# A change to a kernel

A Trainium2 kernel in raw Bass. Each change is traced through the code before it is run; then its result is given, and at the end why.

## The inputs

From the reference program:

~~~python
D_MODEL = 1024
BATCH = 1
SEQ = 1024
DEPTH = 1
DEC_BATCH = 8
DEC_SEQ = 1
PAST_LEN = 256
PAGE_SIZE = 128
N_HEADS = 8
HEAD_DIM = 64
V_DIM = 2 * HEAD_DIM
QK_WIDTH = N_HEADS * 2 * HEAD_DIM
ATTN_WIDTH = N_HEADS * V_DIM
ROPE_THETA = 10000.0
Q_BLOCK = 128
POOL_WINDOWS = (2, 4, 8, 16)
POOL_GROUPS = len(POOL_WINDOWS)
POOL_GROUP_DIM = 128
POOL_WIDTH = POOL_GROUPS * POOL_GROUP_DIM
POOL_OUT_DIM = D_MODEL // POOL_GROUPS
POOL_BUF = max(POOL_WINDOWS) - 1
N_BRANCHES = 2
IN_COLS = 2 * QK_WIDTH + ATTN_WIDTH + POOL_WIDTH + N_BRANCHES * D_MODEL
N_GROUPS = 4
EXPERTS_PER_GROUP = 4
N_EXPERTS = N_GROUPS * EXPERTS_PER_GROUP
TOP_K_IN_GROUP = 2
EXPERT_FF = D_MODEL // 4
LN_EPS = 1e-5
SUBLN_EPS = 1e-5
N_MOD = 6
kernel_name = "hybrid_pool_diffattn_hmoe_decode_step"
~~~

The reference program's inputs, by name, type and shape:

~~~text
x_prompt: float32 [1, 1024, 1024]
x_sample: float32 [8, 1, 1024]
cache_k: float32 [1, 20, 128, 8, 2, 64]
cache_v: float32 [1, 20, 128, 8, 128]
state_pool: float32 [1, 8, 15, 512]
page_table: int32 [8, 2]
c_prompt: float32 [1, 1024]
c_sample: float32 [8, 1024]
w_ada: float32 [1, 1024, 6144]
b_ada: float32 [1, 6144]
w_in: float32 [1, 1024, 5632]
lambda_q1: float32 [1, 64]
lambda_k1: float32 [1, 64]
lambda_q2: float32 [1, 64]
lambda_k2: float32 [1, 64]
subln_g: float32 [1, 128]
w_pool: float32 [1, 4, 128, 256]
pool_scale: float32 [1, 1024]
w_out: float32 [1, 1024, 1024]
ln1_g: float32 [1, 1024]
ln1_b: float32 [1, 1024]
w_group: float32 [1, 1024, 4]
b_group: float32 [1, 4]
w_router: float32 [1, 1024, 16]
b_router: float32 [1, 16]
w_e_gate: float32 [1, 16, 1024, 256]
w_e_up: float32 [1, 16, 1024, 256]
w_e_down: float32 [1, 16, 256, 1024]
ln2_g: float32 [1, 1024]
ln2_b: float32 [1, 1024]
~~~

## The kernel

This version passes the check below. Parts that the changes do not touch are left out, as marked.

~~~python
from contextlib import ExitStack
import numpy as np
import concourse.bass as bass
from concourse import mybir
F32 = mybir.dt.float32
F32R = mybir.dt.float32r
BF16 = mybir.dt.bfloat16
I32 = mybir.dt.int32
U32 = mybir.dt.uint32
ALU = mybir.AluOpType
ACT = mybir.ActivationFunctionType
AX = mybir.AxisListType
P = 128
D = 1024
KC = D // P
SEQ = 1024
NS = 8
T = SEQ + NS
PIECE = T // 3
NT = SEQ // P
H = 8
# ... lines 22 to 30 left out
NE = NG * EPG
FF = 256
ALPHA = 2.0 ** 0.25
LAM_INIT = 0.2
EPS = 1e-5
NMOD = 6
SLOT_TILES = (2 * T + NE * (P - 1)) // P
SLOTS = SLOT_TILES * P
# ... lines 39 to 77 left out
    def __init__(self, sem, per, first=0):
        self.sem, self.per, self.first = sem, per, first
# ... lines 80 to 83 left out
class Chain:
    def __init__(self, eng, sem):
        self.eng, self.sem, self.base, self.n = eng, sem, 0, 0
    def __call__(self, ins):
        self.n += 1
        ins.then_inc(self.sem, 1)
        self.eng.wait_ge(self.sem, self.base + self.n)
    def loop(self, start, end, per):
        chain = self
        class _Loop:
            def __enter__(self):
                self.before = chain.n
                self.cm = chain.eng.Fori(start, end)
                i = self.cm.__enter__()
                chain.base = (i - start) * per if start else i * per
                return i
            def __exit__(self, *a):
                r = self.cm.__exit__(*a)
                used = chain.n - self.before
                assert used == per or a[0], ("chained instructions in a turn", used)
                chain.base, chain.n = 0, self.before + per * (end - start)
                return r
        return _Loop()
# ... lines 107 to 109 left out
def _build(nc, ctx, I, O):
    def sb(name, shape, dt):
        return ctx.enter_context(nc.sbuf_tensor(name, shape, dt))
    def sem(name):
        return ctx.enter_context(nc.semaphore(name))
# ... lines 115 to 127 left out
        def take(self, n, *dims):
            a = self.t[:, self.at:self.at + n]
            self.at += n
            assert self.at <= self.size, (self.at, self.size)
            if len(dims) == 2:
                a = a.rearrange("p (a b) -> p a b", a=dims[0])
            if len(dims) == 3:
                a = a.rearrange("p (a b c) -> p a b c", a=dims[0], b=dims[1])
            return a
# ... lines 137 to 143 left out
    PB = ctx.enter_context(nc.psum_tensor("PB", [P, 512], F32))
# ... lines 145 to 164 left out
    stat = smp.take(12, 2, 6)
    mv = smp.take(2)
    rstd1 = smp.take(1)
    pt = sb("pt", [1, 16], I32)
    mod_d = dram("mod_d", [9, NMOD * D])
# ... lines 170 to 174 left out
    y_d = dram("y_d", [SLOTS, D])
    x_p = I["x_prompt"].rearrange("b s d -> (b s) d")
    x_s = I["x_sample"].rearrange("b s d -> (b s) d")
    w_in = I["w_in"][0].rearrange("(k p) n -> p k n", p=P)
    w_ada = I["w_ada"][0].rearrange("(k p) n -> p k n", p=P)
    y_p = O[0].rearrange("b s d -> (b s) d")
    y_s = O[1].rearrange("b s d -> (b s) d")
# ... lines 182 to 185 left out
    ck = I["cache_k"][0].rearrange("n p h m d -> n p h (m d)")
    cv = I["cache_v"][0]
    stage_done = sem("stage_done")
    def stage_end(eng, n):
        eng.sem_inc(stage_done, 1)
        eng.wait_ge(stage_done, 5 * (n + 1))
# ... lines 192 to 198 stand in the diff
    crow = f.take(D)
    modrow = [crow[:, 256 * b:256 * b + 256] for b in range(3)]
    badab = [f.take(256) for _ in range(3)]
    sTc = f.take(72, 8, 9)
    AW = 256
    adaw = [f.take(KC * AW, KC, AW) for _ in range(3)]
# ... lines 205 to 209 left out
    hT = [r.take(KC * T, KC, T) for _ in range(2)]
    whl = [[r.take(KC * P, KC, P) for _ in range(2)] for _ in range(2)]
# ... lines 212 to 252 left out
    pool_split, pool_ready, pool_out = sem("pool_split"), sem("pool_ready"), sem("pool_out")
    pool_st = [sem(f"pool_st{i}") for i in range(2)]
# ... lines 255 to 257 left out
    pooled_done = sem("pooled_done")
# ... lines 259 to 288 left out
    def ev(name, per, first=0):
        return Event(sem(name), per, first)
# ... lines 291 to 302 left out
    k_landed, v_landed = sem("kpages_landed"), sem("vpages_landed")
    poolc_landed = sem("poolc_landed")
    mg_st = sem("merged_stored")
    kout_st, vout_st, kvs_st = sem("kout_stored"), sem("vout_stored"), sem("kvs_stored")
    qzero = sem("qzero")
    f = Pool_(F, NF)
    wo32 = f.take(4096, 4, D)
    mt32 = [f.take(D, KC, P) for _ in range(2)]
    x3 = [f.take(D) for _ in range(2)]
    y3 = f.take(D)
    x1t = [f.take(D) for _ in range(2)]
    h2t = [f.take(D) for _ in range(2)]
    h2T = f.take(D, KC, P)
    g1b, sc2b, sh2b, l1g, l1b = [f.take(D) for _ in range(5)]
    r3 = Pool_(R, NR)
    wo = [r3.take(KC * D, KC, D) for _ in range(2)]
    mhl = [[r3.take(D, KC, P) for _ in range(2)] for _ in range(2)]
# ... lines 320 to 326 stand in the diff
    wout_ready, wout_used = sem("wout_ready"), sem("wout_used")
    var_done, std_done = sem("var_done"), sem("std_done")
    h2_done = sem("h2_done")
    x1_st, h2_st = [sem(f"x1_st{i}") for i in range(2)], [sem(f"h2_st{i}") for i in range(2)]
    h2T_ready, h2T_copied, rl_ready, rl_used = sem("h2T_ready"), sem("h2T_copied"), sem("rl_ready"), sem("rl_used")
    x1_ready = sem("x1_ready")
    w1c, w2c = sb("w1c", [P, 9], F32), sb("w2c", [P, 9], F32)
    slot = [sb(f"slot{i}", [P, 9], U32) for i in range(2)]
    toku = sb("toku", [P, 9], U32)
# ... lines 336 to 342 stand in the diff
    base = f.take(17)
    tef = f.take(32 * 16, 32, 16)
    te32 = f.take(32)
    pref = f.take(160, 10, 16)
    tokz = f.take(32)
# ... lines 348 to 364 left out
    gu = [[r4.take(KC * 512, KC, 512) for _ in range(2)] for _ in range(2)]
    dn = [[r4.take(2 * D, 2, D) for _ in range(2)] for _ in range(2)]
    hg = [[r4.take(D, KC, P) for _ in range(2)] for _ in range(2)]
# ... lines 368 to 370 left out
    xg_landed = [sem(f"xg_landed{i}") for i in range(2)]
# ... lines 372 to 374 left out
    g_hi, g_lo, u_lo, dn_hi, dn_lo = sem("g_hi"), sem("g_lo"), sem("u_lo"), sem("dn_hi"), sem("dn_lo")
    gu_used, dn_used = sem("gu_used"), sem("dn_used")
    silu_ok, av_done, avT_ready, avT_hi, avT_lo = sem("silu_ok"), sem("av_done"), sem("avT_ready"), sem("avT_hi"), sem("avT_lo")
    y_copied = sem("y_copied")
# ... lines 379 to 392 stand in the diff
    def landed_value(h, c):
        if c % 2 == 0:
            return h * 48 + 16 * (2 + c // 2 + 1)
# ... lines 396 to 399 left out
    def _(sp):
        with nc.allow_non_contiguous_dma(reason="small tables by feature"):
            sp.dma_start(cst[:, :], I["cst"]).then_inc(ld_c, 16)
            sp.dma_start(crow[0:1, :], I["c_prompt"]).then_inc(ld_c, 16)
            sp.dma_start(crow[1:9, :], I["c_sample"]).then_inc(ld_c, 16)
            for n in range(NADA):
# ... lines 406 to 409 left out
                sp.dma_start(badab[b][0:9, 0:AW], I["b_ada"][:, n * AW:(n + 1) * AW].to_broadcast([9, AW])).then_inc(ld_ada[b], 16)
                if n < NT:
                    sp.dma_start(xr[:, n, :], x_p[n * P:(n + 1) * P, :]).then_inc(ld_x, 16)
                if n == NT:
                    sp.dma_start(xr[0:NS, NT, :], x_s).then_inc(ld_x, 16)
                    sp.dma_start(cossin, I["rope"]).then_inc(ld_small, 16)
                    sp.dma_start(sublng, I["subln_g"][0].rearrange("(p o) -> p o", o=1)).then_inc(ld_small, 16)
                    sp.dma_start(pscale, I["pool_scale"][0].rearrange("(k p) -> p k", p=P)).then_inc(ld_small, 16)
                    sp.dma_start(pt[:, :], I["page_table"].rearrange("b j -> (b j)").rearrange("(o n) -> o n", o=1)).then_inc(ld_small, 16)
                    for m, name in enumerate(("lambda_q1", "lambda_k1", "lambda_q2", "lambda_k2")):
                        sp.dma_start(lamv[:, m, :], I[name].to_broadcast([P, 64])).then_inc(ld_small, 16)
            sp.wait_ge(ld_small, 16 * 8)
            stage_end(sp, 0)
            def chunk(h, c):
                before = -1 if c == 0 else c - 2 if c > 1 else -2
                w_lo.wait(sp, h, before)
                w_hi.wait(sp, h, before)
                col = h * P + COLS[c]
                sp.dma_start(wraw2[c % 2], w_in[:, :, bass.ds(col, P)]).then_inc(w_landed[c % 2], 16)
            def wchunk(col, b, landed):
                sp.dma_start(wraw[b], w_in[:, :, bass.ds(col, P)]).then_inc(w_landed[b], 16)
            sp.dma_start(stt[0:120, :], I["state_pool"][0].rearrange("b r c -> (b r) c")).then_inc(ld_pool, 16)
            for g in range(4):
# ... lines 433 to 436 left out
                if g == 1:
                    sp.dma_start(wp32, I["w_pool"][0].rearrange("g p n -> p g n")).then_inc(wp_landed, 16)
            sp.dma_start(O[7][0, :, 0:BUF - 1, :], I["state_pool"][0, :, 1:BUF, :]).then_inc(state_st, 16)
            chunk(0, 0)
            chunk(0, 1)
            for b in range(2):
                sp.wait_ge(pool_st[b], 16 * 4)
# ... lines 444 to 446 left out
            def pages(h, table, landed):
                apart(sp)
                for n in range(16):
                    page = sp.value_load(pt[0:1, n:n + 1], min_val=0, max_val=N_PHYS - 1)
                    sp.dma_start(KV[:, n, :], table[bass.ds(page, 1), :, bass.ds(h, 1), :]
                                 .rearrange("a p h d -> (a p) (h d)")).then_inc(landed, 16)
            def step(h, nxt, first):
# ... lines 454 to 460 left out
                if not first:
                    sp.wait_ge(mg_st, h * 16)
                sp.dma_start(poolc, pool_d[bass.ds(h, 1), :, :].rearrange("a p n -> (a p) n")).then_inc(poolc_landed, 16)
                sT_done.wait(sp, h, 0)
                pages(h, cv, v_landed)
# ... lines 466 to 471 left out
            with sp.Fori(1, H - 1) as h:
                step(h, True, False)
            step(H - 1, False, False)
# ... lines 475 to 507 stand in the diff
            for b in range(2):
                sp.wait_ge(x1_st[b], 16 * (5 if b == 0 else 4))
                sp.wait_ge(h2_st[b], 16 * (5 if b == 0 else 4))
            sp.wait_ge(tok_st, 16 * 18)
            stage_end(sp, 3)
            def experts(n, b, later):
                if later is not None:
                    sp.wait_ge(xg_landed[b], later)
                    apart(sp)
                e = sp.value_load(te[0:1, bass.ds(n, 1)], min_val=0, max_val=NE - 1)
                sp.dma_start(idx[b][:, :], tok_d[bass.ds(n * P, P), :]).then_inc(idx_landed[b], 16)
                if later is not None:
                    sp.wait_ge(g_hi, n * 4 - 4)
                    sp.wait_ge(g_lo, n * 2 - 2)
                sp.dma_start(raw_g[b], I["w_e_gate"][0, bass.ds(e, 1)].rearrange("a (k p) n -> p (a k) n", p=P)).then_inc(e_landed[b], 16)
                if later is not None:
                    sp.wait_ge(u_lo, n * 2 - 2)
                sp.dma_start(raw_u[b], I["w_e_up"][0, bass.ds(e, 1)].rearrange("a (k p) n -> p (a k) n", p=P)).then_inc(e_landed[b], 16)
# ... lines 526 to 528 left out
                sp.dma_start(raw_d[b], I["w_e_down"][0, bass.ds(e, 1)].rearrange("a (k p) n -> p (a k) n", p=P)).then_inc(d_landed[b], 16)
# ... lines 530 to 534 left out
            for b in range(2):
                sp.wait_ge(y_st[b], 16 * (SLOT_TILES // 2 + 1))
            stage_end(sp, 4)
            sp.dma_start(g2b, mod_d[0:1, 5 * D:6 * D].to_broadcast([P, D])).then_inc(tab5, 16)
            sp.dma_start(l2g, I["ln2_g"].to_broadcast([P, D])).then_inc(tab5, 16)
            sp.dma_start(l2b, I["ln2_b"].to_broadcast([P, D])).then_inc(tab5, 16)
            for t in range(NT + 1):
                rows = P if t < NT else NS
                if t >= 2:
                    sp.wait_ge(m5_used, t - 1)
                sp.dma_start(x5[t % 2][0:rows, :], x1_d[t * P:t * P + rows, :]).then_inc(x5_landed[t % 2], 16)
            sp.wait_ge(m5_used, NT)
            sp.dma_start(g2b[0:NS, :], mod_d[1:9, 5 * D:6 * D]).then_inc(tab5, 16)
            sp.wait_ge(out_st[0], ST5 + 16 * 5)
            sp.wait_ge(out_st[1], ST5 + 16 * 4)
    @block.tensor
    def _(pe):
# ... lines 552 to 629 left out
        def proj(h, n, first=False):
# ... lines 631 to 705 left out
        def step(h, nxt, first):
# ... lines 707 to 718 left out
            for i in range(8):
# ... lines 720 to 753 left out
                if i == 6:
                    w8_done.wait(pe, h, 0)
                    wt_lo.wait(pe, h, 4)
                    pe.wait_ge(v_landed, (h + 1) * 256)
# ... lines 758 to 780 left out
                kv_rows(0, n - 9)
        step(0, True, True)
        with pe.Fori(1, H - 1) as h:
# ... lines 784 to 826 stand in the diff
        stage_end(pe, 3)
        def turn_rows(n, b, landed, later):
            pe.wait_ge(xg_landed[b], landed)
            if later:
                pe.wait_ge(hg_lo, 2 * n)
            for k in range(KC):
# ... lines 833 to 836 left out
        def gate_up(n, b, later):
            pe.wait_ge(hg_hi, n * 2 + 2)
            pe.wait_ge(hg_lo, n * 2 + 2)
            if later:
# ... lines 841 to 867 left out
        def tile4(n, b, landed, before, more=True):
# ... lines 869 to 887 left out
    def _(act):
        A = Chain(act, a_chain)
# ... lines 890 to 892 left out
        def act_(out, in_, func=ACT.Copy, **kw):
            return nc.scalar.activation(out, in_, func, **kw)
# ... lines 895 to 899 left out
        for n in range(NADA):
            act.wait_ge(ada_row, n + 1)
            act.dma_start(mod_d[:, n * AW:(n + 1) * AW], modrow[n % 3][0:9, 0:AW]).then_inc(ada_st[n % 3], 16)
# ... lines 903 to 918 left out
        def pooling(g):
# ... lines 920 to 928 left out
            if g:
                act.wait_ge(pool_ready, 6 * g)
# ... lines 931 to 968 left out
        def take(h, n, first=False):
            if not first:
                if n == 0:
                    qk_lo.wait(act, h, -1)
                if n == 3:
                    kt_ready.wait(act, h, -1)
            piece_ready.wait(act, h, n)
            bank = Sb[n % 4] if first else PB
            cols = slice((n % 3) * PIECE, (n % 3 + 1) * PIECE)
            if n < 6:
                dst = (q32, k32)[n // 3][:, cols]
                sig(act_(dst, bank[:, 0:PIECE]), piece_copied, h, n)
                if n:
                    piece_rope.wait(act, h, n - 1)
                for g, src in enumerate((1, 0, 3, 2)):
                    last = act_(swp[32 * g:32 * g + 32, :], dst[32 * src:32 * src + 32, :])
                sig(last, swap_done, h, n)
            elif n < 9:
                sig(act_(v32[:, cols], bank[:, 0:PIECE]), piece_copied, h, n)
            else:
                sig(act_(gate[(n - 9) // 3][:, cols], bank[:, 0:PIECE], ACT.Sigmoid), piece_copied, h, n)
        def rows(h, n, first=False):
# ... lines 991 to 995 left out
            if n < 4:
                dst = (kout, vt32)[n // 2]
# ... lines 998 to 1036 left out
        def step(h, nxt, first):
# ... lines 1038 to 1093 left out
            act.dma_start(mg_d[bass.ds(h, 1), :, :].rearrange("a p n -> (a p) n"), poolc).then_inc(mg_st, 16)
# ... lines 1095 to 1108 left out
        n_a = A.n
        step(0, True, True)
        with A.loop(1, H - 1, A.n - n_a) as h:
            step(h, True, False)
        step(H - 1, False, False)
        act.wait_ge(kout_st, 16 * H)
# ... lines 1115 to 1133 stand in the diff
            if not (isinstance(n, int) and n == 0):
# ... lines 1135 to 1151 stand in the diff
        act_(r9[2], r9[3], ACT.Exp).then_inc(route_exp_done, 1)
        act.wait_ge(route_exp_done, 2)
        act.wait_ge(h2T_copied, 9)
        stage_end(act, 3)
        def gate_up_hi(n, b, landed):
            act.wait_ge(e_landed[b], landed)
# ... lines 1158 to 1161 left out
        def silu4(n, b, later):
            act.wait_ge(gu_used, n + 1)
            if later:
                act.wait_ge(av_done, n)
            act_(silu, Sb[b][:, 0:FF], ACT.Silu).then_inc(silu_ok, 1)
        def rows_out(n, b, st):
# ... lines 1168 to 1172 left out
            act.dma_start(y_d[bass.ds(n * P, P), :], yv[b]).then_inc(y_st[b], 16)
        def act_hi(n, later):
# ... lines 1175 to 1177 left out
            act_(aT[0], PB[:, 0:FF].rearrange("p (a b) -> p a b", a=2)).then_inc(avT_hi, 1)
# ... lines 1179 to 1182 left out
        def down_hi(n, b, landed, later):
            act.wait_ge(d_landed[b], landed)
# ... lines 1185 to 1188 left out
        def tile4(n, b, i, before, more=True):
# ... lines 1190 to 1197 left out
            silu4(n, b, before >= 1)
            down_hi(n, b, i * 16 + 16, before >= 2)
        for b in range(2):
            act.sem_inc(y_st[b], 16)
# ... lines 1202 to 1205 left out
        with act.Fori(1, SLOT_TILES // 2 - 1) as i:
            for b in range(2):
                tile4(i * 2 + b, b, i, 2)
        tile4(SLOT_TILES - 2, 0, SLOT_TILES // 2 - 1, 2)
        tile4(SLOT_TILES - 1, 1, SLOT_TILES // 2 - 1, 2, more=False)
        act_hi(SLOT_TILES - 1, True)
# ... lines 1212 to 1223 stand in the diff
        TT, TS, STT = nc.vector.tensor_tensor, nc.vector.tensor_scalar, nc.vector.scalar_tensor_tensor
        def sig(ins, event, h, k):
            ins.then_inc(event.sem, 1)
            event.wait(dve, h, k)
        def mark(ins, semaphore, value):
            ins.then_inc(semaphore, 1)
            dve.wait_ge(semaphore, value)
        def rsum(out, in_):
            return nc.vector.tensor_reduce(out, in_, AX.X, ALU.add)
# ... lines 1233 to 1282 left out
        for g, win in enumerate(WIN):
# ... lines 1284 to 1286 left out
            for l in range(g + 1):
                w, dst = 1 << l, (sA, sB)[l % 2]
# ... lines 1289 to 1301 left out
        def rope(h, n):
            cols = slice((n % 3) * PIECE, (n % 3 + 1) * PIECE)
            dst = (q32, k32)[n // 3][:, cols]
# ... lines 1305 to 1346 left out
        def page_products(h):
            qbc_ready.wait(dve, h, 0)
            dve.wait_ge(k_landed, (h + 1) * 256)
# ... lines 1350 to 1376 left out
        def merge_gates(h):
# ... lines 1378 to 1380 left out
            dve.wait_ge(poolc_landed, (h + 1) * 16)
# ... lines 1382 to 1427 left out
        n_v = V.n
        step(0, True)
        with V.loop(1, H - 1, V.n - n_v) as h:
# ... lines 1431 to 1500 stand in the diff
        def first_max(values, m, scratch, hot):
            V(rmax(m, values))
            V(TT(scratch, values, bc(m, 4), ALU.is_equal))
# ... lines 1504 to 1506 left out
        gl = rlv[:, :, 0:4]
        first_max(gl, r9[0], rt36[0], oh_g)
        mark(TT(rt36[1], gl, bc(r9[0], 4), ALU.subtract), route_exp, 1)
        hg44 = oh_g.rearrange("p t (g o) -> p t g o", o=1).to_broadcast([P, 9, 4, 4])
        M14 = M1.rearrange("p t (g e) -> p t g e", g=4)
        M24 = M2.rearrange("p t (g e) -> p t g e", g=4)
        for t in range(9):
            V(TT(M14[:, t], rlv[:, t, 4:20].rearrange("p (g e) -> p g e", g=4), hg44[:, t], ALU.mult))
        V(rsum(esel, M1.rearrange("p t (g e) -> p t e g", g=4)))
        first_max(esel, r9[2], oh2, oh1)
        V(STT(out=esel, in0=oh1, scalar=-BIG, in1=esel, op0=ALU.mult, op1=ALU.add))
# ... lines 1518 to 1554 left out
        def gate_lo(n, b):
            for q in range(2):
                k = slice(4 * q, 4 * q + 4)
                dve.wait_ge(g_hi, n * 4 + (2 * q + 1))
                TT(gu[b][1][:, k, 0:FF], raw_g[b][:, k, :], gu[b][0][:, k, 0:FF].bitcast(F32), ALU.subtract).then_inc(g_lo, 1)
# ... lines 1560 to 1564 left out
        def act_lo(n):
            dve.wait_ge(avT_hi, n + 1)
            TT(aT[1], PB[:, 0:FF].rearrange("p (a b) -> p a b", a=2), aT[0].bitcast(F32), ALU.subtract).then_inc(avT_lo, 1)
        def rows_lo(n, b):
            for q in range(2):
                dve.wait_ge(hg_hi, n * 2 + (q + 1))
                TT(hg[b][1][:, 4 * q:4 * q + 4, :], TB[q][:, :].rearrange("p (a b) -> p a b", a=4),
                   hg[b][0][:, 4 * q:4 * q + 4, :].bitcast(F32), ALU.subtract).then_inc(hg_lo, 1)
        def down_lo(n, b):
            for c in range(2):
                dve.wait_ge(dn_hi, n * 2 + (c + 1))
                TT(dn[b][1][:, c, :], raw_d[b][:, c, :], dn[b][0][:, c, :].bitcast(F32), ALU.subtract).then_inc(dn_lo, 1)
        def tile4(n, b, before, more=True):
# ... lines 1578 to 1589 left out
        with dve.Fori(1, SLOT_TILES // 2 - 1) as i:
            for b in range(2):
                tile4(i * 2 + b, b, 2)
        tile4(SLOT_TILES - 2, 0, 2)
        tile4(SLOT_TILES - 1, 1, 2, more=False)
        act_lo(SLOT_TILES - 1)
        stage_end(dve, 4)
        dve.wait_ge(tab5, 48)
        V(TS(g2b, g2b, 1.0, None, ALU.add))
        for t in range(NT + 1):
            b, rows = t % 2, P if t < NT else NS
# ... lines 1601 to 1615 stand in the diff
            cols = slice(512 * (m % 2), 512 * (m % 2) + 512)
            pool.wait_ge(h_hi, m + 1)
            nc.gpsimd.tensor_tensor(hT[1][:, m // 2, cols], h32[m % 2], hT[0][:, m // 2, cols].bitcast(F32), ALU.subtract).then_inc(h_lo, 1)
        pool.wait_ge(h_lo, 16)
        stage_end(pool, 0)
        for g in range(4):
            pool.wait_ge(w_landed[g % 2], 16 * (g // 2 + 1))
            w_hi.wait_first(pool, g)
            nc.gpsimd.tensor_tensor(whl[g % 2][1], wraw[g % 2], whl[g % 2][0].bitcast(F32), ALU.subtract).then_inc(w_lo.sem, 1)
        w_lo.wait_first(pool, 3)
        stage_end(pool, 1)
        def split(h, c):
            pool.wait_ge(w_landed[c % 2], landed_value(h, c))
            w_hi.wait(pool, h, c)
            nc.gpsimd.tensor_tensor(whl[c % 2][1], wraw2[c % 2], whl[c % 2][0].bitcast(F32), ALU.subtract).then_inc(w_lo.sem, 1)
        for c in range(5):
            split(0, c)
        for c in range(5):
            split(1, c)
        with pool.Fori(1, H - 1) as h:
# ... lines 1636 to 1644 stand in the diff
        for t in range(NT + 1):
            rows = P if t < NT else NS
            for c in range(2):
                nc.gpsimd.indirect_dma_start(
                    out=tok_d, out_offset=bass.IndirectOffsetOnAxis(ap=slot[c][0:rows, t:t + 1], axis=0),
                    in_=toku[0:rows, t:t + 1], in_offset=None).then_inc(tok_st, 16)
        stage_end(pool, 3)
        def gather(n, b, landed, later):
            pool.wait_ge(idx_landed[b], landed)
            if later:
                pool.wait_ge(xgT_ready, n * 2 - 2)
                apart(pool)
            nc.gpsimd.indirect_dma_start(
                out=xg[b], out_offset=None, in_=h2_d,
                in_offset=bass.IndirectOffsetOnAxis(ap=idx[b][:, 0:1], axis=0)).then_inc(xg_landed[b], 16)
        def up_lo(n, b):
            for q in range(2):
                k = slice(4 * q, 4 * q + 4)
                pool.wait_ge(g_hi, n * 4 + (2 * q + 2))
                nc.gpsimd.tensor_tensor(gu[b][1][:, k, FF:2 * FF], raw_u[b][:, k, :], gu[b][0][:, k, FF:2 * FF].bitcast(F32), ALU.subtract)\
# ... lines 1665 to 1670 left out
        with pool.Fori(1, SLOT_TILES // 2 - 1) as i:
            for b in range(2):
                gather(i * 2 + (b + 1), 1 - b, i * 16 + 16 * (b + 1), True)
                up_lo(i * 2 + b, b)
        gather(SLOT_TILES - 1, 1, 16 * (SLOT_TILES // 2), True)
# ... lines 1676 to 1689 stand in the diff
       "w_group", "b_group", "w_router", "b_router", "w_e_gate", "w_e_up", "w_e_down", "ln2_g", "ln2_b"]
OUTS = [(1, SEQ, D), (NS, 1, D), (1, 1, SEQ, H, 2, HD), (1, 1, SEQ, H, P), (1, 1, BUF, 512),
        (1, NS, 1, H, 2, HD), (1, NS, 1, H, P), (1, NS, BUF, 512)]
def kernel(**inputs):
# ... lines 1694 to 1698 left out
    for name in INS + ["cst", "rope"]:
        a = np.ascontiguousarray(cst if name == "cst" else rope if name == "rope" else inputs[name])
        arrays[f"in_{name}"] = a
        ins[name] = nc.dram_tensor(f"in_{name}", a.shape, mybir.dt.from_np(a.dtype), kind="ExternalInput").ap()
# ... lines 1703 to 1706 left out
~~~

## The check

Each version is built for the chip and then run in the instruction-level simulator with its race detector on. The run must end, and the outputs must be finite and agree with the reference within bounds. A version can fail by a data race, a semaphore race, a deadlock, NaN or inf, wrong values, a read of memory that it has not written, or a refusal by the build. The simulator fills memory that was never written with NaN and refuses most reads of bytes that still belong to an earlier tile.

## Change 1, to the kernel above

~~~diff
--- before.py
+++ after.py
@@ -192,7 +192,7 @@
     waits_apart = sem("waits_apart")
     def apart(eng):
         eng.sem_inc(waits_apart, 1)
-    v_chain, a_chain = sem("vector_chain"), sem("scalar_chain")
+    v_chain, a_chain, p_chain = sem("vector_chain"), sem("scalar_chain"), sem("gpsimd_chain")
     f = Pool_(F, NF)
     cossin = f.take(2 * T, 2, T)
     xr = f.take(9 * D, 9, D)
@@ -320,7 +320,9 @@
     wrgv = f.take(KC * 20, KC, 20)
     brg = f.take(20)
     rlv = f.take(180, 9, 20)
-    wo_landed, wo_hi, wo_lo = sem("wo_landed"), sem("wo_hi"), sem("wo_lo")
+    wo_landed, WO = [k_landed, v_landed, poolc_landed, kvs_st], [256 * H, 256 * H, 16 * H, 32 * H]
+    x3_landed, X3 = pool_st, 16 * 4
+    wo_hi, wo_lo = sem("wo_hi"), sem("wo_lo")
     tab_landed = sem("tab_landed")
     m_landed = [sem(f"m_landed{i}") for i in range(2)]
     m_hi, m_lo = sem("m_hi"), sem("m_lo")
@@ -336,7 +338,7 @@
     te = sb("te", [1, 32], I32)
     route_exp, route_exp_done = sem("route_exp"), sem("route_exp_done")
     m_mask, pos_ready, slots_done = sem("m_mask"), sem("pos_ready"), sem("slots_done")
-    zero_done, zero_st, tok_st = sem("zero_done"), sem("zero_st"), sem("tok_st")
+    zero_st, tok_st = sem("zero_st"), sem("tok_st")
     f = Pool_(F, NF)
     M1, M2, M12, slotf = [f.take(144, 9, 16) for _ in range(4)]
     cnt = f.take(16)
@@ -379,14 +381,16 @@
     y_st = [sem(f"y_st{i}") for i in range(2)]
     f = Pool_(F, NF)
     x5 = [f.take(D) for _ in range(2)]
-    ya = [f.take(D) for _ in range(2)]
-    yb = [f.take(D) for _ in range(2)]
-    m5 = f.take(D)
+    ya = [f.take(D) for _ in range(3)]
+    yb = [f.take(D) for _ in range(3)]
+    m5 = [f.take(D) for _ in range(2)]
     o5 = [f.take(D) for _ in range(2)]
     g2b, l2g, l2b = [f.take(D) for _ in range(3)]
     x5_landed, LD5 = ld_ada[0:2], 32 * (NADA // 3)
     out_st, ST5 = ada_st[0:2], 16 * (NADA // 3)
-    y5_landed = [sem(f"y5_landed{i}") for i in range(2)]
+    y5_landed, Y5 = [xg_landed[0], xg_landed[1], tok_st], [16 * (SLOT_TILES // 2), 16 * (SLOT_TILES // 2), 32 * (NT + 1)]
+    scaled5, SC5 = pooled_done, 4
+    gained5, GA5 = pool_ready, 24
     tab5 = sem("tab5")
     out_ready = sem("out_ready")
     m5_used = sem("m5_used")
@@ -475,33 +479,42 @@
             sp.wait_ge(mg_st, 16 * H)
             stage_end(sp, 2)
             wov = I["w_out"][0].rearrange("(k p) n -> p k n", p=P)
-            for q in range(2):
-                if q:
-                    sp.wait_ge(wo_lo, 1)
-                    sp.wait_ge(wo_hi, 1)
-                sp.dma_start(wo32, wov[:, 4 * q:4 * q + 4, :]).then_inc(wo_landed, 16)
-                if q == 0:
-                    sp.dma_start(wrgv[:, :, 0:4], I["w_group"][0].rearrange("(k p) n -> p k n", p=P)).then_inc(tab_landed, 16)
-                    sp.dma_start(wrgv[:, :, 4:20], I["w_router"][0].rearrange("(k p) n -> p k n", p=P)).then_inc(tab_landed, 16)
-                    sp.dma_start(brg[:, 0:4], I["b_group"].to_broadcast([P, 4])).then_inc(tab_landed, 16)
-                    sp.dma_start(brg[:, 4:20], I["b_router"].to_broadcast([P, 16])).then_inc(tab_landed, 16)
-                    sp.dma_start(g1b, mod_d[0:1, 2 * D:3 * D].to_broadcast([P, D])).then_inc(tab_landed, 16)
-                    sp.dma_start(sh2b, mod_d[0:1, 3 * D:4 * D].to_broadcast([P, D])).then_inc(tab_landed, 16)
-                    sp.dma_start(sc2b, mod_d[0:1, 4 * D:5 * D].to_broadcast([P, D])).then_inc(tab_landed, 16)
-                    sp.dma_start(l1g, I["ln1_g"].to_broadcast([P, D])).then_inc(tab_landed, 16)
-                    sp.dma_start(l1b, I["ln1_b"].to_broadcast([P, D])).then_inc(tab_landed, 16)
-            def tile3(t, i, b, rows, wait):
+            def w_out_chunk(k):
+                if k >= 4:
+                    sp.wait_ge(wo_lo, k - 3)
+                    sp.wait_ge(wo_hi, k - 3)
+                sp.dma_start(wo32[:, k % 4, :], wov[:, k, :]).then_inc(wo_landed[k % 4], 16)
+            def tile3(t, b, rows, wait):
                 if wait:
-                    sp.wait_ge(h2_done, i * 2 + (b - 1))
+                    sp.wait_ge(m_hi, t - 1)
+                    sp.wait_ge(m_lo, t - 1)
                 sp.dma_start(mt32[b][:, :, 0:rows], mg_d.rearrange("k p n -> p k n")[:, :, bass.ds(t * P, rows)]).then_inc(m_landed[b], 16)
-                sp.dma_start(x3[b][0:rows, :], (x_p[bass.ds(t * P, rows), :] if rows == P else x_s)).then_inc(m_landed[b], 16)
-            tile3(0, 0, 0, P, False)
-            tile3(1, 0, 1, P, False)
+                if wait:
+                    sp.wait_ge(x1_ready, t - 1)
+                sp.dma_start(x3[b][0:rows, :], (x_p[bass.ds(t * P, rows), :] if rows == P else x_s)).then_inc(x3_landed[b], 16)
+            w_out_chunk(0)
+            w_out_chunk(1)
+            tile3(0, 0, P, False)
+            w_out_chunk(2)
+            w_out_chunk(3)
+            tile3(1, 1, P, False)
+            for k in range(4, 8):
+                w_out_chunk(k)
+            sp.dma_start(g1b, mod_d[0:1, 2 * D:3 * D].to_broadcast([P, D])).then_inc(tab_landed, 16)
+            sp.dma_start(l1g, I["ln1_g"].to_broadcast([P, D])).then_inc(tab_landed, 16)
+            sp.dma_start(l1b, I["ln1_b"].to_broadcast([P, D])).then_inc(tab_landed, 16)
+            sp.dma_start(sh2b, mod_d[0:1, 3 * D:4 * D].to_broadcast([P, D])).then_inc(tab_landed, 16)
+            sp.dma_start(sc2b, mod_d[0:1, 4 * D:5 * D].to_broadcast([P, D])).then_inc(tab_landed, 16)
+            sp.dma_start(wrgv[:, :, 0:4], I["w_group"][0].rearrange("(k p) n -> p k n", p=P)).then_inc(tab_landed, 16)
+            sp.dma_start(wrgv[:, :, 4:20], I["w_router"][0].rearrange("(k p) n -> p k n", p=P)).then_inc(tab_landed, 16)
+            sp.dma_start(brg[:, 0:4], I["b_group"].to_broadcast([P, 4])).then_inc(tab_landed, 16)
+            sp.dma_start(brg[:, 4:20], I["b_router"].to_broadcast([P, 16])).then_inc(tab_landed, 16)
             with sp.Fori(1, NT // 2) as i:
                 for b in range(2):
-                    tile3(i * 2 + b, i, b, P, True)
-            tile3(NT, NT // 2, 0, NS, True)
+                    tile3(i * 2 + b, b, P, True)
+            tile3(NT, 0, NS, True)
             sp.wait_ge(h2_done, NT)
+            sp.wait_ge(x1_ready, NT)
             sp.dma_start(g1b[0:NS, :], mod_d[1:9, 2 * D:3 * D]).then_inc(tab_landed, 16)
             sp.dma_start(sh2b[0:NS, :], mod_d[1:9, 3 * D:4 * D]).then_inc(tab_landed, 16)
             sp.dma_start(sc2b[0:NS, :], mod_d[1:9, 4 * D:5 * D]).then_inc(tab_landed, 16)
@@ -784,43 +797,40 @@
             step(h, True, False)
         step(H - 1, False, False)
         stage_end(pe, 2)
-        pe.wait_ge(wo_hi, 2)
-        pe.wait_ge(wo_lo, 2)
-        pe.wait_ge(tab_landed, 16 * 9)
-        def project(n, b, rows):
+        def project(n, b, rows, first=False):
             pe.wait_ge(m_hi, n + 1)
             pe.wait_ge(m_lo, n + 1)
             if not (isinstance(n, int) and n < 2):
                 pe.wait_ge(wout_used, n - 1)
             for q in range(2):
                 for k in range(KC):
+                    if first and q == 0:
+                        pe.wait_ge(wo_hi, k + 1)
+                        pe.wait_ge(wo_lo, k + 1)
                     last = mm3(S[0:rows, 1024 * b + 512 * q:1024 * b + 512 * q + 512], [m[:, k, 0:rows] for m in mhl[b]],
                                [w[:, k, 512 * q:512 * q + 512] for w in wo], start=(k == 0), stop=(k == KC - 1))
             last.then_inc(wout_ready, 1)
-        def router(n, b, rows):
+        def router_later(n, b, rows):
             pe.wait_ge(h2_done, n + 1)
-            if not (isinstance(n, int) and n == 0):
-                pe.wait_ge(h2T_copied, n)
             for k in range(KC):
                 last = tr(TB[k // 4][:, (k % 4) * P:(k % 4) * P + rows], h2t[b][0:rows, k * P:(k + 1) * P], ident[0:rows, 0:rows])
             last.then_inc(h2T_ready, 1)
             pe.wait_ge(h2T_copied, n + 1)
-            if not (isinstance(n, int) and n == 0):
-                pe.wait_ge(rl_used, n)
+            pe.wait_ge(rl_used, n + 1)
             for k in range(KC):
                 last = mm(PB[0:rows, 0:20], h2T[:, k, 0:rows], wrgv[:, k, :], start=(k == 0), stop=(k == KC - 1))
             last.then_inc(rl_ready, 1)
-        project(0, 0, P)
+        project(0, 0, P, True)
         project(1, 1, P)
-        router(0, 0, P)
+        pe.wait_ge(tab_landed, 16 * 9)
         with pe.Fori(1, NT // 2) as i:
-            project(i * 2, 0, P)
-            router(i * 2 - 1, 1, P)
-            project(i * 2 + 1, 1, P)
-            router(i * 2, 0, P)
+            for b in range(2):
+                project(i * 2 + b, b, P)
+                router_later(i * 2 + b - 2, b, P)
         project(NT, 0, NS)
-        router(NT - 1, 1, P)
-        router(NT, 0, NS)
+        router_later(NT - 2, 0, P)
+        router_later(NT - 1, 1, P)
+        router_later(NT, 0, NS)
         pe.wait_ge(m_mask, 1)
         mm(TB[0][:, 0:144], trib[:, :], Mb[:, :], start=True, stop=True)
         mm(TB[1][:, 0:144], onesb[:, :], Mb[:, :], start=True, stop=True).then_inc(pos_ready, 1)
@@ -1115,19 +1125,17 @@
         act.wait_ge(vout_st, 16 * H)
         act.wait_ge(kvs_st, 32 * H)
         stage_end(act, 2)
-        for q in range(2):
-            act.wait_ge(wo_landed, 16 * (q + 1))
-            act_(wo[0][:, 4 * q:4 * q + 4, :], wo32).then_inc(wo_hi, 1)
-        def tile3(n, b, rows, landed, i):
+        def tile3(n, b, rows, landed):
             act.wait_ge(m_landed[b], landed)
-            if i:
+            if not (isinstance(n, int) and n < 2):
                 act.wait_ge(wout_ready, n - 1)
             act_(mhl[b][0][:, :, 0:rows], mt32[b][:, :, 0:rows]).then_inc(m_hi, 1)
-        def norm3(n, b, rows):
+        def deviation(n, b, rows):
             act.wait_ge(var_done, n + 1)
             act_(rstd1[0:rows, :], mv[0:rows, 1:2], ACT.Sqrt, bias=const("eps")[0:rows, :]).then_inc(std_done, 1)
             act.wait_ge(x1_ready, n + 1)
             act.dma_start(x1_d[bass.ds(n * P, rows), :], x1t[b][0:rows, :]).then_inc(x1_st[b], 16)
+        def columns(n, b, rows):
             act.wait_ge(h2_done, n + 1)
             act.dma_start(h2_d[bass.ds(n * P, rows), :], h2t[b][0:rows, :]).then_inc(h2_st[b], 16)
             act.wait_ge(h2T_ready, n + 1)
@@ -1135,17 +1143,29 @@
                 act.wait_ge(rl_ready, n)
             A(act_(h2T[:, 0:4, 0:rows], TB[0][:, :].rearrange("p (a b) -> p a b", a=4)[:, :, 0:rows]))
             act_(h2T[:, 4:8, 0:rows], TB[1][:, :].rearrange("p (a b) -> p a b", a=4)[:, :, 0:rows]).then_inc(h2T_copied, 1)
-        tile3(0, 0, P, 32, False)
-        tile3(1, 1, P, 32, False)
-        norm3(0, 0, P)
-        with A.loop(1, NT // 2, 2) as i:
-            tile3(i * 2, 0, P, i * 32 + 32, True)
-            norm3(i * 2 - 1, 1, P)
-            tile3(i * 2 + 1, 1, P, i * 32 + 32, True)
-            norm3(i * 2, 0, P)
-        tile3(NT, 0, NS, 32 * 5, True)
-        norm3(NT - 1, 1, P)
-        norm3(NT, 0, NS)
+        for k in range(KC):
+            if k in (2, 4):
+                tile3(k // 2 - 1, k // 2 - 1, P, 16)
+            act.wait_ge(wo_landed[k % 4], WO[k % 4] + 16 * (k // 4 + 1))
+            act_(wo[0][:, k, :], wo32[:, k % 4, :]).then_inc(wo_hi, 1)
+        deviation(0, 0, P)
+        tile3(2, 0, P, 32)
+        deviation(1, 1, P)
+        with A.loop(1, NT // 2 - 1, 2) as i:
+            for b in range(2):
+                tile3(i * 2 + (b + 1), 1 - b, P, i * 16 + 16 * (1 + b))
+                columns(i * 2 + (b - 2), b, P)
+                deviation(i * 2 + b, b, P)
+        tile3(NT - 1, 1, P, 16 * 4)
+        columns(NT - 4, 0, P)
+        deviation(NT - 2, 0, P)
+        tile3(NT, 0, NS, 16 * 5)
+        columns(NT - 3, 1, P)
+        deviation(NT - 1, 1, P)
+        columns(NT - 2, 0, P)
+        deviation(NT, 0, NS)
+        columns(NT - 1, 1, P)
+        columns(NT, 0, NS)
         act.wait_ge(route_exp, 1)
         act_(rt36[0], rt36[1], ACT.Exp).then_inc(route_exp_done, 1)
         act.wait_ge(route_exp, 2)
@@ -1212,12 +1232,18 @@
         rows_out(SLOT_TILES - 2, 0, 16 * (SLOT_TILES // 2))
         rows_out(SLOT_TILES - 1, 1, 16 * (SLOT_TILES // 2))
         stage_end(act, 4)
+        def store5(t):
+            act.wait_ge(out_ready, t + 1)
+            act.dma_start(y_p[t * P:(t + 1) * P, :] if t < NT else y_s, o5[t % 2][0:P if t < NT else NS, :]).then_inc(out_st[t % 2], 16)
         for t in range(NT + 1):
             rows = P if t < NT else NS
+            act.wait_ge(y5_landed[t % 3], Y5[t % 3] + 32 * (t // 3 + 1))
+            act_(ya[t % 3][0:rows, :], ya[t % 3][0:rows, :], ACT.Copy, scale=w1c[0:rows, t:t + 1]).then_inc(scaled5, 1)
             act.wait_ge(var_done, NT + 1 + t + 1)
             act_(rstd1[0:rows, :], mv[0:rows, 1:2], ACT.Sqrt, bias=const("eps")[0:rows, :]).then_inc(std_done, 1)
-            act.wait_ge(out_ready, t + 1)
-            act.dma_start(y_p[t * P:(t + 1) * P, :] if t < NT else y_s, o5[t % 2][0:rows, :]).then_inc(out_st[t % 2], 16)
+            if t:
+                store5(t - 1)
+        store5(NT)
     @block.vector
     def _(dve):
         V = Chain(dve, v_chain)
@@ -1431,70 +1457,48 @@
             step(h, True)
         step(H - 1, False)
         stage_end(dve, 2)
-        for q in range(2):
-            dve.wait_ge(wo_hi, q + 1)
-            mark(TT(wo[1][:, 4 * q:4 * q + 4, :], wo32, wo[0][:, 4 * q:4 * q + 4, :].bitcast(F32), ALU.subtract), wo_lo, q + 1)
+        for k in range(KC):
+            dve.wait_ge(wo_hi, k + 1)
+            mark(TT(wo[1][:, k, :], wo32[:, k % 4, :], wo[0][:, k, :].bitcast(F32), ALU.subtract), wo_lo, k + 1)
         dve.wait_ge(tab_landed, 16 * 9)
         V(TS(g1b, g1b, 1.0, None, ALU.add))
         V(TS(sc2b, sc2b, 1.0, None, ALU.add))
         V(nc.vector.memset(rlv, 0.0))
-        def m_rest(n, b, rows, later):
-            dve.wait_ge(m_hi, n + 1)
-            if later:
-                dve.wait_ge(wout_ready, n - 1)
-            mark(TT(mhl[b][1][:, :, 0:rows], mt32[b][:, :, 0:rows], mhl[b][0][:, :, 0:rows].bitcast(F32), ALU.subtract), m_lo, n + 1)
-        def layer_norm(y, rows, var, std, n, gain, bias, out):
+        dve.sem_inc(rl_used, 1)
+        def normalise(y, rows, n, gain):
             for q in range(2):
                 V(nc.vector.bn_stats(stat[0:rows, q, :], y[0:rows, 512 * q:512 * q + 512]))
             apart(dve)
-            mark(nc.vector.bn_aggr(mv[0:rows, :], stat[0:rows, :, :].rearrange("p a b -> p (a b)")), var, n + 1)
-            dve.wait_ge(std, n + 1)
+            mark(nc.vector.bn_aggr(mv[0:rows, :], stat[0:rows, :, :].rearrange("p a b -> p (a b)")), var_done, n + 1)
+            dve.wait_ge(std_done, n + 1)
             V(nc.vector.reciprocal(rstd1[0:rows, :], rstd1[0:rows, :]))
             V(TS(y[0:rows, :], y[0:rows, :], mv[0:rows, 0:1], rstd1[0:rows, :], ALU.subtract, ALU.mult))
-            V(TT(y[0:rows, :], y[0:rows, :], gain[0:rows, :], ALU.mult))
-            return TT(out[0:rows, :], y[0:rows, :], bias[0:rows, :], ALU.add)
+            return TT(y[0:rows, :], y[0:rows, :], gain[0:rows, :], ALU.mult)
         def norm3(n, b, rows, before):
             dve.wait_ge(wout_ready, n + 1)
             mark(TT(y3[0:rows, :], S[0:rows, 1024 * b:1024 * b + 1024], g1b[0:rows, :], ALU.mult), wout_used, n + 1)
+            dve.wait_ge(x3_landed[b], before * 16 + (X3 + 16))
             V(STT(out=y3[0:rows, :], in0=x3[b][0:rows, :], scalar=ALPHA, in1=y3[0:rows, :], op0=ALU.mult, op1=ALU.add))
-            if before is not None:
+            V(normalise(y3, rows, n, l1g))
+            if not (isinstance(n, int) and n < 2):
                 dve.wait_ge(x1_st[b], before * 16)
-                dve.wait_ge(h2_st[b], before * 16)
-                dve.wait_ge(h2T_ready, n - 1)
-            mark(layer_norm(y3, rows, var_done, std_done, n, l1g, l1b, x1t[b]), x1_ready, n + 1)
-            V(TT(h2t[b][0:rows, :], x1t[b][0:rows, :], sc2b[0:rows, :], ALU.mult))
-            mark(TT(h2t[b][0:rows, :], h2t[b][0:rows, :], sh2b[0:rows, :], ALU.add), h2_done, n + 1)
+                dve.wait_ge(h2_done, n - 1)
+            mark(TT(x1t[b][0:rows, :], y3[0:rows, :], l1b[0:rows, :], ALU.add), x1_ready, n + 1)
         def logits(n, rows):
             dve.wait_ge(rl_ready, n + 1)
-            mark(TT(rlv[0:rows, bass.ds(n, 1), :].rearrange("p a n -> p (a n)"), PB[0:rows, 0:20], brg[0:rows, :], ALU.add), rl_used, n + 1)
-        m_rest(0, 0, P, False)
-        m_rest(1, 1, P, False)
-        norm3(0, 0, P, None)
-        m_rest(2, 0, P, True)
-        norm3(1, 1, P, None)
-        logits(0, P)
-        m_rest(3, 1, P, True)
-        norm3(2, 0, P, 1)
-        logits(1, P)
-        n_v = V.n
-        def turn3(i):
-            m_rest(i * 2, 0, P, True)
-            norm3(i * 2 - 1, 1, P, i - 1)
-            logits(i * 2 - 2, P)
-            m_rest(i * 2 + 1, 1, P, True)
-            norm3(i * 2, 0, P, i)
-            logits(i * 2 - 1, P)
-        with V.loop(2, NT // 2, 2 * 7) as i:
-            turn3(i)
-        m_rest(NT, 0, NS, True)
-        norm3(NT - 1, 1, P, 3)
-        logits(NT - 2, P)
+            mark(TT(rlv[0:rows, bass.ds(n, 1), :].rearrange("p a n -> p (a n)"), PB[0:rows, 0:20], brg[0:rows, :], ALU.add), rl_used, n + 2)
+        norm3(0, 0, P, 0)
+        norm3(1, 1, P, 0)
+        with V.loop(1, NT // 2, 2 * 6) as i:
+            for b in range(2):
+                norm3(i * 2 + b, b, P, i)
+                logits(i * 2 + (b - 2), P)
         dve.wait_ge(tab_landed, 16 * 12)
         V(TS(g1b[0:NS, :], g1b[0:NS, :], 1.0, None, ALU.add))
         V(TS(sc2b[0:NS, :], sc2b[0:NS, :], 1.0, None, ALU.add))
         norm3(NT, 0, NS, 4)
-        logits(NT - 1, P)
-        logits(NT, NS)
+        for n in range(NT - 2, NT + 1):
+            logits(n, P if n < NT else NS)
         def bc(a, n):
             return a.rearrange("p (t o) -> p t o", o=1).to_broadcast([P, 9, n])
         dec = const("dec").rearrange("p (o n) -> p o n", o=1).to_broadcast([P, 9, 4])
@@ -1601,15 +1605,16 @@
             if t == NT:
                 dve.wait_ge(tab5, 64)
                 V(TS(g2b[0:NS, :], g2b[0:NS, :], 1.0, None, ALU.add))
-            dve.wait_ge(y5_landed[b], 32 * (t // 2 + 1))
-            V(TS(m5[0:rows, :], ya[b][0:rows, :], w1c[0:rows, t:t + 1], None, ALU.mult))
-            V(STT(out=m5[0:rows, :], in0=yb[b][0:rows, :], scalar=w2c[0:rows, t:t + 1], in1=m5[0:rows, :], op0=ALU.mult, op1=ALU.add))
-            V(TT(m5[0:rows, :], m5[0:rows, :], g2b[0:rows, :], ALU.mult))
+            dve.wait_ge(y5_landed[t % 3], Y5[t % 3] + 32 * (t // 3 + 1))
+            dve.wait_ge(scaled5, SC5 + t + 1)
+            if t >= 2:
+                dve.wait_ge(out_ready, t - 1)
+            m = m5[b]
+            V(STT(out=m[0:rows, :], in0=yb[t % 3][0:rows, :], scalar=w2c[0:rows, t:t + 1], in1=ya[t % 3][0:rows, :], op0=ALU.mult, op1=ALU.add))
+            V(TT(m[0:rows, :], m[0:rows, :], g2b[0:rows, :], ALU.mult))
             dve.wait_ge(x5_landed[b], LD5 + 16 * (t // 2 + 1))
-            mark(STT(out=m5[0:rows, :], in0=x5[b][0:rows, :], scalar=ALPHA, in1=m5[0:rows, :], op0=ALU.mult, op1=ALU.add), m5_used, t + 1)
-            if t >= 2:
-                dve.wait_ge(out_st[b], ST5 + 16 * (t // 2))
-            mark(layer_norm(m5, rows, var_done, std_done, NT + 1 + t, l2g, l2b, o5[b]), out_ready, t + 1)
+            mark(STT(out=m[0:rows, :], in0=x5[b][0:rows, :], scalar=ALPHA, in1=m[0:rows, :], op0=ALU.mult, op1=ALU.add), m5_used, t + 1)
+            mark(normalise(m, rows, NT + 1 + t, l2g), gained5, GA5 + t + 1)
     @block.gpsimd
     def _(pool):
         for m in range(16):
@@ -1636,9 +1641,35 @@
             for c in range(5):
                 split(h + 1, c)
         stage_end(pool, 2)
-        pool.wait_ge(wo_lo, 2)
-        nc.gpsimd.memset(tokz, 0.0).then_inc(zero_done, 1)
-        pool.wait_ge(zero_done, 1)
+        G = Chain(pool, p_chain)
+        def m_rest(n, b, rows):
+            pool.wait_ge(m_hi, n + 1)
+            nc.gpsimd.tensor_tensor(mhl[b][1][:, :, 0:rows], mt32[b][:, :, 0:rows], mhl[b][0][:, :, 0:rows].bitcast(F32), ALU.subtract)\
+                .then_inc(m_lo, 1)
+        def second_input(n, b, rows, before):
+            pool.wait_ge(x1_ready, n + 1)
+            if not (isinstance(n, int) and n < 2):
+                pool.wait_ge(h2_st[b], before * 16)
+                pool.wait_ge(h2T_ready, n - 1)
+            G(nc.gpsimd.tensor_tensor(h2t[b][0:rows, :], x1t[b][0:rows, :], sc2b[0:rows, :], ALU.mult))
+            nc.gpsimd.tensor_tensor(h2t[b][0:rows, :], h2t[b][0:rows, :], sh2b[0:rows, :], ALU.add).then_inc(h2_done, 1)
+        m_rest(0, 0, P)
+        m_rest(1, 1, P)
+        second_input(0, 0, P, 0)
+        m_rest(2, 0, P)
+        second_input(1, 1, P, 0)
+        with G.loop(1, NT // 2 - 1, 2) as i:
+            for b in range(2):
+                m_rest(i * 2 + (b + 1), 1 - b, P)
+                second_input(i * 2 + b, b, P, i)
+        m_rest(NT - 1, 1, P)
+        second_input(NT - 2, 0, P, 3)
+        m_rest(NT, 0, NS)
+        second_input(NT - 1, 1, P, 3)
+        second_input(NT, 0, NS, 4)
+        pool.wait_ge(wo_lo, KC)
+        pool.wait_ge(h2T_ready, NT + 1)
+        G(nc.gpsimd.memset(tokz, 0.0))
         pool.dma_start(tok_d.rearrange("(p n) o -> p (n o)", p=P), tokz.bitcast(U32)).then_inc(zero_st, 16)
         pool.wait_ge(zero_st, 16)
         pool.wait_ge(slots_done, 1)
@@ -1676,14 +1707,23 @@
         up_lo(SLOT_TILES - 2, 0)
         up_lo(SLOT_TILES - 1, 1)
         stage_end(pool, 4)
+        def gather5(t):
+            if t >= 3:
+                pool.wait_ge(m5_used, t - 2)
+            for c, dst in enumerate((ya, yb)):
+                nc.gpsimd.indirect_dma_start(
+                    out=dst[t % 3][0:P if t < NT else NS, :], out_offset=None, in_=y_d,
+                    in_offset=bass.IndirectOffsetOnAxis(ap=slot[c][0:P if t < NT else NS, t:t + 1], axis=0)).then_inc(y5_landed[t % 3], 16)
+        gather5(0)
+        gather5(1)
         for t in range(NT + 1):
             b, rows = t % 2, P if t < NT else NS
+            if t + 2 <= NT:
+                gather5(t + 2)
+            pool.wait_ge(gained5, GA5 + t + 1)
             if t >= 2:
-                pool.wait_ge(m5_used, t - 1)
-            for c, dst in enumerate((ya, yb)):
-                nc.gpsimd.indirect_dma_start(
-                    out=dst[b][0:rows, :], out_offset=None, in_=y_d,
-                    in_offset=bass.IndirectOffsetOnAxis(ap=slot[c][0:rows, t:t + 1], axis=0)).then_inc(y5_landed[b], 16)
+                pool.wait_ge(out_st[b], ST5 + 16 * (t // 2))
+            nc.gpsimd.tensor_tensor(o5[b][0:rows, :], m5[b][0:rows, :], l2b[0:rows, :], ALU.add).then_inc(out_ready, 1)
 INS = ["x_prompt", "x_sample", "cache_k", "cache_v", "state_pool", "page_table", "c_prompt", "c_sample",
        "w_ada", "b_ada", "w_in", "lambda_q1", "lambda_k1", "lambda_q2", "lambda_k2", "subln_g",
        "w_pool", "pool_scale", "w_out", "ln1_g", "ln1_b",
~~~

### Trace

1. Hunks in order.
 - New semaphore `p_chain`.
 - `wo_landed` becomes four reused semaphores with bases `WO`; `x3_landed` is `pool_st` with base 64.
 - `zero_done` goes.
 - Stage 5 tiles: `ya`, `yb` three deep, `m5` two deep. `y5_landed`, `scaled5`, `gained5` are reused semaphores with bases.
 - SP: w_out in eight chunks through `wo32[:, k % 4]`, with separate landings for `mt32` and `x3`.
 - PE: `router_later` runs two tiles behind `project`.
 - ACT: `deviation` and `columns` replace `norm3`; stage 5 gains a scaling and `store5`.
 - DVE: eight low halves, `normalise`, later `logits`; stage 5 hands the bias add away.
 - Pool: `m_rest`, `second_input`, `tokz` memset, `gather5`, and the final add into `o5`.

2. Reused bases.
 - `k_landed` and `v_landed` are waited for at `(h + 1) * 256`, so they end at 2048; `poolc_landed` ends at 16*8.
 - `kvs_st` is waited for at `32 * H` before `stage_end(act, 2)`. These match `WO`.
 - `pool_st[b]` is waited for at `16 * 4`, matching `X3`.
 - `SLOT_TILES` = (2064 + 2032)//128 = 32, so each `xg_landed` ends at 16*16 = 256. `tok_st` ends at 18*16 = 288 = 32*9, and SP waits for it. `Y5` matches both.
 - `pool_ready` gets six per group (`6 * g`), hence 24. The increments of `pooled_done` are in left-out lines, so `SC5 = 4` cannot be checked from print.

3. w_out chunks. Can chunk 4 overwrite `wo32[:, 0]` too early? SP waits `wo_lo` and `wo_hi` at 1, so ACT and DVE have finished with chunk 0. Chunk 7 waits for 4. ACT's wait for k=0 is 2048+16, and k=4 can add to that semaphore only after `wo_hi` 1, so no other increment can meet it. `project(0, 0, P, True)` waits `wo_hi` and `wo_lo` at k+1 before each k. Before k=2 and k=4 ACT runs `tile3` for tiles 0 and 1, whose loads SP issued before chunk 4. No circle forms.

4. `mt32` counts. ACT waits 16 for tiles 0 and 1, then 32 for tile 2. Loop i=1 has tile 3 at 32 and tile 4 at 48; i=2 has tile 5 at 48 and tile 6 at 64; then tile 7 at 64 and tile 8 at 80. Each equals the landings on that parity. SP reloads tile t after `m_hi` and `m_lo` reach t-1, so tile t-2 is read by both engines. For `mhl[b]`, ACT waits `wout_ready` n-1 and Pool waits for `m_hi` n+1 behind it, so PE's reads of tile n-2 are over for both halves.

5. `x3`. DVE waits `before * 16 + 80`: tile 0 at 80, tile 2 (i=1) at 96, tile 7 (i=3) at 128, tile 8 at 144 = 64 + 5*16. SP issues tile t after `x1_ready` t-1, past the STT read of tile t-2.

6. `x1t` is now read by Pool and by a DMA. DVE waits `x1_st[b]` at before*16 and `h2_done` at n-1. For n=2 that is 16 and 1: store 0 landed and `second_input(0)` complete. `h2t[b]` is rewritten after `h2_st[b]` and `h2T_ready` n-1; n=6 asks 48 with stores 0, 2, 4 issued, n=8 asks 64. Pool's first multiply feeds the in-place add on the same partitions, and `G(...)` waits for its completion. The Trainium skill warns about consecutive Pool instructions reading partitions another core wrote; this is elementwise and waited.

7. Chain counts. `G.loop` uses two per turn, one per `second_input`; declared 2. `A.loop` has one `A(...)` per `columns`, two per turn; declared 2. `norm3` chains STT, two `bn_stats`, reciprocal, TS and the returned gain multiply: 6; declared 2*6.

8. First trips across engines. PE does project 0, 1, then i=1: project 2 needs `m_hi` 3 and `m_lo` 3. ACT gives the first after `deviation(0)`; Pool the second after `second_input(0)`. Then router 0 needs `h2_done` 1 and, after its transposes, `h2T_copied` 1. ACT reaches `columns(0)` after tile3(3), which needs `wout_ready` 2 and a load gated by `m_lo` 2 and `x1_ready` 1. DVE's norm3(2) needs `std_done` 3 from `deviation(2)`, behind `columns(0)`, which needs only router 0's transposes. For i=1, b=1, project(3) needs m_rest(3), ahead of `second_input(2)` on Pool. Everything advances.

9. Middle and last trips. At i=3, router 5 waits `rl_used` 6 from logits(4), issued before norm3(7). PE then does project(8), which needs m_rest(8) and hence tile3(8) after `deviation(6)`. `columns(5)` needs router 5, placed before project(8). SP waits `h2_done` 8 and `x1_ready` 8 before touching rows of `g1b`, `sh2b`, `sc2b`; second_input(7) needs `h2T_ready` 6 and `h2_st[1]` 48, both from tile 5. norm3(8) needs `std_done` 9 from `deviation(8)`, behind `columns(6)`, which needs router 6's transposes. Router 6's `rl_used` 7 comes from logits(5), before the tail. Router 7 waits 8, from logits(6) after norm3(8), and `deviation(8)` does not depend on router 7. No cycle.

10. PSUM. TB is refilled by router n after router n-1's wait for `h2T_copied` n. PB is refilled after `rl_used` n+1: the added `sem_inc` gives 1 and logits(n) raises it to n+2, so router n follows logits(n-1). `h2T` is overwritten after `rl_ready` n. S halves wait on `wout_used` n-1.

11. Table rows. The sample-row load could race with Pool's use of `sc2b`; `sp.wait_ge(h2_done, NT)` orders it. DVE's +1 on those rows precedes `x1_ready` 9, which Pool awaits. The first landing counts nine DMAs, matching 16*9; the next three give 12.

12. `tokz` aliases `wo32`: offset 576+16+17+512+32+160 = 1313, below 4096. Pool waits `wo_lo` 8, past both readers. Memset is chained before its DMA, and `zero_st` is awaited before the scatter.

13. Stage 5 gather. `gather5(3)` rewrites `ya[0]`, `yb[0]` after `m5_used` 1, which follows DVE's wait on `scaled5` and its read of both. Landings: t=3 waits base+64 and t=8 base+96, three uses per slot. ACT's in-place Copy with a [rows,1] scale fits the engine: the Trainium skill (ScalarE activation LUTs) allows a per-partition scale pointer.

14. Stage 5 output. `m5[b]` is rewritten after `out_ready` t-1, so Pool has read tile t-2. `o5[b]` waits `out_st[b]` at ST5+16*(t//2); t=2 needs store 0, which ACT issues during t=1. ACT's store5(t-1) waits `out_ready` t; Pool's add for t-1 needs `gained5` of t-1, already past, and gather t+1 needs only `m5_used` t-1. `var_done` and `std_done` continue at 9+t+1. `l2b` landed before DVE's `tab5` 48, ahead of `gained5`. Fifteen D tiles in F are fewer than the stage 3 layout.

15. Every printed count and ordering closes. The riskiest new access is Pool's read of `x1t` and `sc2b` while DVE and SP move on, closed by `dve.wait_ge(h2_done, n - 1)` and `sp.wait_ge(h2_done, NT)`. The remaining doubt is the unseen final value of `pooled_done` and other hidden increments. The forecast is that the version passes.

Verdict before the run: it passes the check (chance of passing: 82 in 100).

### Result

The version passed the check.

## Why change 1 passed

A near version failed with a semaphore race:

~~~text
SemaphoreRace: Activation (I-7015) waits for semaphore $185 kpages_landed >= 2064, which can be met by SP (I-1746) (incremented it to 2064) and also by SP (I-1750) (incremented it to 2080): on hardware the wait may pass after either.
~~~

From that version to this one:

~~~diff
--- before.py
+++ after.py
@@ -321,5 +321,5 @@
     brg = f.take(20)
     rlv = f.take(180, 9, 20)
-    wo_landed, WO = [k_landed, v_landed], 256 * H
+    wo_landed, WO = [k_landed, v_landed, poolc_landed, kvs_st], [256 * H, 256 * H, 16 * H, 32 * H]
     x3_landed, X3 = pool_st, 16 * 4
     wo_hi, wo_lo = sem("wo_hi"), sem("wo_lo")
@@ -389,5 +389,5 @@
     x5_landed, LD5 = ld_ada[0:2], 32 * (NADA // 3)
     out_st, ST5 = ada_st[0:2], 16 * (NADA // 3)
-    y5_landed, Y5 = [kout_st, vout_st, mg_st], 16 * H
+    y5_landed, Y5 = [xg_landed[0], xg_landed[1], tok_st], [16 * (SLOT_TILES // 2), 16 * (SLOT_TILES // 2), 32 * (NT + 1)]
     scaled5, SC5 = pooled_done, 4
     gained5, GA5 = pool_ready, 24
@@ -484,5 +484,5 @@
                     sp.wait_ge(wo_lo, k - 3)
                     sp.wait_ge(wo_hi, k - 3)
-                sp.dma_start(wo32[:, k % 4, :], wov[:, k, :]).then_inc(wo_landed[k % 2], 16)
+                sp.dma_start(wo32[:, k % 4, :], wov[:, k, :]).then_inc(wo_landed[k % 4], 16)
             def tile3(t, b, rows, wait):
                 if wait:
@@ -1147,5 +1147,5 @@
             if k in (2, 4):
                 tile3(k // 2 - 1, k // 2 - 1, P, 16)
-            act.wait_ge(wo_landed[k % 2], WO + 16 * (k // 2 + 1))
+            act.wait_ge(wo_landed[k % 4], WO[k % 4] + 16 * (k // 4 + 1))
             act_(wo[0][:, k, :], wo32[:, k % 4, :]).then_inc(wo_hi, 1)
         deviation(0, 0, P)
@@ -1238,5 +1238,5 @@
         for t in range(NT + 1):
             rows = P if t < NT else NS
-            act.wait_ge(y5_landed[t % 3], Y5 + 32 * (t // 3 + 1))
+            act.wait_ge(y5_landed[t % 3], Y5[t % 3] + 32 * (t // 3 + 1))
             act_(ya[t % 3][0:rows, :], ya[t % 3][0:rows, :], ACT.Copy, scale=w1c[0:rows, t:t + 1]).then_inc(scaled5, 1)
             act.wait_ge(var_done, NT + 1 + t + 1)
@@ -1606,5 +1606,5 @@
                 dve.wait_ge(tab5, 64)
                 V(TS(g2b[0:NS, :], g2b[0:NS, :], 1.0, None, ALU.add))
-            dve.wait_ge(y5_landed[t % 3], Y5 + 32 * (t // 3 + 1))
+            dve.wait_ge(y5_landed[t % 3], Y5[t % 3] + 32 * (t // 3 + 1))
             dve.wait_ge(scaled5, SC5 + t + 1)
             if t >= 2:
~~~

The easiest place to break is the w_out load. SP issues chunks 0 to 3 with no wait on a consumer (`if k >= 4`), so all four may be in flight at once.

The near version signalled `wo_landed[k % 2]`, putting chunks 0 and 2 both on `kpages_landed`, base 256*8 = 2048. ACT's wait for chunk 0 was 2064. The message names two SP increments, to 2064 and 2080, that can each meet it. They are likely the DMAs of chunks 0 and 2.

The passing version uses `wo_landed[k % 4]` with four semaphores and per-semaphore bases `WO[k % 4]`. The next DMA on a semaphore is then chunk k+4. SP issues it only after `sp.wait_ge(wo_hi, k - 3)`, and ACT raises `wo_hi` for the earlier chunk only after passing that chunk's landing wait. For chunk 0 the values are 2064, then `wo_hi` 1, then chunk 4 to 2080.

The deciding rule is behind the message: a wait must not be satisfiable by an increment that it did not count and that is ordered neither after the wait nor after the increments it counted. The Trainium skill's DMA page agrees for the chip: with two DMAs in flight on one semaphore, early engine completions of the later one can fill the count, so it asks for one semaphore per in-flight slot. The near version on a chip was not run.

The trace in hindsight. The forecast was right. Step 3 decided it: "k=4 can add to that semaphore only after `wo_hi` 1, so no other increment can meet it" is exactly the ordering the near version lacked for chunk 2. Step 15 ranked Pool's reads of `x1t` and `sc2b` as riskiest, while the known near failure sat in step 3's lines; that access was closed correctly too. Step 2 left `SC5 = 4` open and took `pool_ready` at 24 from `6 * g`; both rest on left-out increments. The pass makes bases that let a wait through early unlikely, but prints neither final value.

To carry over. When a change loads chunks by DMA into several slots and reuses semaphores for the landings, count the DMAs that can be in flight before the first consumer-gated issue. Check that no wait counts only some of those that share a semaphore, and that the next DMA on each is issued only after the earlier landing wait has passed or after the DMAs it counts have landed.
